# A change to a kernel

A Trainium2 kernel in raw Bass. Each change is traced through the code before it is run; then its result is given, and at the end why.

## The inputs

From the reference program:

~~~python
D_MODEL = 1024
BATCH = 1
SEQ = 2048
DEPTH = 1
CHUNK = 64
N_META = 16
HEAD_DIM = 64
N_Q_HEADS = 16
N_KV_HEADS = 2
Q_PER_KV = N_Q_HEADS // N_KV_HEADS
ATTN_WIDTH = N_Q_HEADS * HEAD_DIM
KV_WIDTH = N_KV_HEADS * HEAD_DIM
WINDOW = 128
WINDOW_CHUNKS = WINDOW // CHUNK
ROT_DIM = HEAD_DIM // 4
ROPE_THETA = 500000.0
POOL_WINDOWS = (2, 4, 8, 16)
N_POOL_GROUPS = len(POOL_WINDOWS)
POOL_WIDTH = D_MODEL
POOL_GROUP_DIM = POOL_WIDTH // N_POOL_GROUPS
MIX_WIDTH = ATTN_WIDTH + POOL_WIDTH
SPLIT_SIZES = (ATTN_WIDTH, KV_WIDTH, KV_WIDTH, ATTN_WIDTH, POOL_WIDTH, POOL_WIDTH)
IN_WIDTH = sum(SPLIT_SIZES)
SPLIT_POINTS = tuple(int(s) for s in np.cumsum(SPLIT_SIZES)[:-1])
EPS = 1e-6
NEG_INF = -1e30
kernel_name = "hymba_swa_sink_pool_hybrid"
_drawn_inputs = setup_inputs
def setup_inputs(seed: int = 0) -> dict:
    key = jax.random.key(seed)
    ks = jax.random.split(key, 9)
    f32 = jnp.float32
    x = jax.random.normal(ks[0], (BATCH, SEQ, D_MODEL), f32)
    meta_tokens = jax.random.normal(ks[1], (N_META, D_MODEL), f32)
    norm_gain = 1.0 + 0.02 * jax.random.normal(ks[2], (DEPTH, D_MODEL), f32)
    w_in = jax.random.normal(ks[3], (DEPTH, D_MODEL, IN_WIDTH), f32) * (D_MODEL ** -0.5)
    attn_sinks = jax.random.normal(ks[4], (DEPTH, N_Q_HEADS), f32)
    w_pool = jax.random.normal(ks[5], (DEPTH, N_POOL_GROUPS, POOL_GROUP_DIM, POOL_GROUP_DIM), f32) * (POOL_GROUP_DIM ** -0.5)
    pool_scale = 1.0 + 0.1 * jax.random.normal(ks[6], (DEPTH, POOL_WIDTH), f32)
    w_out = jax.random.normal(ks[7], (DEPTH, MIX_WIDTH, D_MODEL), f32) * (MIX_WIDTH ** -0.5)
    final_norm_gain = 1.0 + 0.02 * jax.random.normal(ks[8], (D_MODEL,), f32)
    return {"x": x, "meta_tokens": meta_tokens, "norm_gain": norm_gain, "w_in": w_in,
            "attn_sinks": attn_sinks, "w_pool": w_pool, "pool_scale": pool_scale,
            "w_out": w_out, "final_norm_gain": final_norm_gain}
def setup_inputs(seed=0):
    import zlib
    import numpy as np
    out = dict(_drawn_inputs(seed))
    spreads = {}
    factors = {'meta_tokens': 2.77, 'norm_gain': 5.472, 'attn_sinks': 8.0, 'final_norm_gain': 2.996}
    for name, (base, spread) in spreads.items():
        noise = np.random.default_rng([zlib.crc32(name.encode()), seed]).standard_normal(out[name].shape)
        drawn = base * np.exp(spread * noise) if base else spread * noise
        out[name] = jnp.asarray(drawn.astype(out[name].dtype))
    for name, factor in factors.items():
        out[name] = (out[name] * factor).astype(out[name].dtype)
    return out
~~~

## The kernel

This version passes the check below. Parts that the changes do not touch are left out, as marked.

~~~python
from contextlib import ExitStack
import numpy as np
import concourse.bass as bass
from concourse import mybir
F32 = mybir.dt.float32
F32R = mybir.dt.float32r
ACT = mybir.ActivationFunctionType
ALU = mybir.AluOpType
AXX = mybir.AxisListType.X
P = 128
D = 1024
KT = D // P
SEQ = 2048
META = 16
CH = 64
HD = 64
HALVES = 2
TOK = SEQ // HALVES
NTT = TOK // P
NCH = TOK // CH
TB = 512
NTB = TOK // TB
HT = 8
PT = 8
NG = 4
KEYS = META + 2 * CH
KPITCH = KEYS + META
META0 = 2 * CH
EPS = 1e-6
SCALE = HD ** -0.5
PRE = 32
A_TILES = 2 + 2 * HT
# ... lines 33 to 39 stand in the diff
BLOCKS = A_TILES + B_BLOCKS + C_BLOCKS
USES = A_TILES + B_BLOCKS
FREES = HT + 4 * NG
def build(nc, x, meta, wa, wb, wp, wo, gain_n, gain_f, consts, ident_d, rot, rot_meta, out):
    ctx = ExitStack()
    with ctx:
        base = 16512
        arena = ctx.enter_context(nc.sbuf_tensor("arena", [P, (229344 - base - 64) // 4], F32))
        cursor = [base]
        def at(offset, name, shape, dt=F32):
            return nc.alloc_sbuf_tensor_at(name, shape, dt, offset=offset)
        def place(name, shape, dt=F32):
            size = 4 * int(np.prod(shape[1:]))
            offset = cursor[0]
# ... lines 54 to 65 stand in the diff
        pll, _ = place("pll", [P, 2, TOK], F32R)
        cos_t = at(pool_at, "cos_t", [P, TOK])
        sin_t = at(pool_at + 4096, "sin_t", [P, TOK])
        gsh = at(pool_at, "gsh", [P, 2, TB], F32R)
        gsl = at(pool_at + 4096, "gsl", [P, 2, TB], F32R)
        gainn = at(pool_at + 8192, "gainn", [P, D])
        swapped = at(pool_at + 12288, "swapped", [P, TOK])
        r_at = cursor[0]
        pth, pth_at = place("pth", [P, 2, TB], F32R)
        ptl, _ = place("ptl", [P, 2, TB], F32R)
        probs = at(pth_at, "probs", [P, 4, 2 * KEYS])
        ptm, _ = place("ptm", [P, TB], F32R)
# ... lines 78 to 90 stand in the diff
        vl, _ = place("vl", [P, 4, HD], F32R)
        vmeta, _ = place("vmeta", [P, P], F32R)
        ident, _ = place("ident", [P, P])
        halo, _ = place("halo", [P, PT, META])
        zmh, _ = place("zmh", [P, KT, META], F32R)
# ... lines 96 to 106 stand in the diff
        kvmask, invw, negfirst = cst[:, 0:2], cst[:, 2:6], cst[:, 6:10]
# ... lines 108 to 113 stand in the diff
        ps = ctx.enter_context(nc.psum_tensor("ps", [P, 8, TB], F32))
        OB, SPARE, PB = 4, 5, (6, 7)
        def sem(name):
# ... lines 117 to 129 stand in the diff
        pb_free = [sem(f"pb_free{i}") for i in range(2)]
        rot_in, rot_sw, rot_mul, rot_done = sem("rot_in"), sem("rot_sw"), sem("rot_mul"), sem("rot_done")
        v_in, v_t, v_tok = sem("v_in"), sem("v_t"), sem("v_tok")
        vmm_r, vm_t, vm_hi, vm_done = sem("vmm_r"), sem("vm_t"), sem("vm_hi"), sem("vm_done")
        m_done, m_ev = sem("m_done"), sem("m_ev")
        km_sw, km_chain, km_done = sem("km_sw"), sem("km_chain"), sem("km_done")
        tanh_r = sem("tanh_r")
# ... lines 137 to 139 left out
        o_done, o_gate = sem("o_done"), sem("o_gate")
        qs_hi, qs_lo, ks_m, ks_hi, qs_ready = sem("qs_hi"), sem("qs_lo"), sem("ks_m"), sem("ks_hi"), sem("qs_ready")
        vw_hi, vw_lo = sem("vw_hi"), sem("vw_lo")
        u_in, u_sum, u_pool, u_hi, u_lo, u_halo = (sem("u_" + n) for n in ("in", "sum", "pool", "hi", "lo", "halo"))
        gs_hi, gs_lo = sem("gs_hi"), sem("gs_lo")
        c_done, h_add = sem("c_done"), sem("h_add")
        f_ssq, f_std, f_rstd, f_out = sem("f_ssq"), sem("f_std"), sem("f_rstd"), sem("f_out")
        zero_r = sem("zero_r")
        eps_r = sem("eps_r")
        psc_r = sem("psc_r")
        def block_a(h, a):
            return BLOCKS * h + a
        def block_b(h, g, r):
            return BLOCKS * h + A_TILES + GROUP_BLOCKS * g + r
        def block_c(h, tg, e):
            return BLOCKS * h + A_TILES + B_BLOCKS + C_STEPS * tg + e
        def use_a(h, a):
            return USES * h + a
        def use_b(h, g, r):
            return USES * h + A_TILES + GROUP_BLOCKS * g + r
        LAST_BLOCK = BLOCKS * HALVES - 1
# ... lines 161 to 166 stand in the diff
            elif h > 0:
                slot_free_c(eng, h - 1, TG, pos)
        def slot_free_c(eng, h, tg, e):
            if not isinstance(e, int) or e >= 2:
                eng.wait_ge(c_used, (TG * h + tg) * (C_STEPS - 1) + e - 1)
            elif tg == 0:
                eng.wait_ge(pb_done[1], USES * (h + 1) + e - 1)
            elif e == 0:
                eng.wait_ge(c_used, (TG * h + tg) * (C_STEPS - 1))
            else:
                eng.wait_ge(c_done, (TG * h + tg) * 2 * TPG)
        SMALL = 256
        def size_b(r):
            return SMALL if r >= 4 else 1024
# ... lines 181 to 224 stand in the diff
                def rotate(r, dst):
                    settle(pool)
                    pool.wait_ge(rot_sw, r + 1)
                    gp.tensor_tensor(rotsrc[:, :], rotsrc[:, :], cos_t[:, :], ALU.mult).then_inc(rot_mul, 1)
                    gp.tensor_tensor(swapped[:, :], swapped[:, :], sin_t[:, :], ALU.mult).then_inc(rot_mul, 1)
                    settle(pool)
# ... lines 231 to 236 left out
                if h == 0:
# ... lines 238 to 253 left out
                    for kv in range(2):
                        last = gp.tensor_tensor(vmm[:, META * kv:META * kv + META], vm[:, :], cst[:, kv:kv + 1].to_broadcast([P, META]), ALU.mult)
# ... lines 256 to 260 left out
                with pool.Fori(0, NCH // 2) as pair:
                    for slot in range(2):
# ... lines 263 to 271 left out
                        pool.wait_ge(ks_m, n + 1)
                        gp.tensor_copy(kh[:, :, keys], kmask[:, :, :]).then_inc(ks_hi, 1)
                        settle(pool)
                        pool.wait_ge(qs_hi, n + 1)
                        gp.tensor_tensor(ql[:, :].rearrange("p (j t) -> p j t", t=CH), qk[:, c, 1:1 + HT, :],
                                         qh[:, :].bitcast(F32).rearrange("p (j t) -> p j t", t=CH), ALU.subtract).then_inc(qs_lo, 1)
# ... lines 278 to 297 stand in the diff
            def split_hi(h, pos, slot, size=1024):
                if isinstance(pos, tuple):
                    b = block_c(h, *pos)
                    slot_free_c(act, h, *pos)
# ... lines 302 to 362 stand in the diff
                    act.wait_ge(vm_t, 1)
                    sc.activation(vmeta[0:32, :], ps[0:32, SPARE, 0:P], ACT.Copy)
                    sc.activation(vmeta[32:64, :], ps[0:32, SPARE, 0:P], ACT.Copy).then_inc(vm_hi, 1)
                def tanh(use, tb):
                    act.wait_ge(pb_done[tb], use + 1)
                    sc.activation(wsum[:, tb * TB:tb * TB + TB], ps[:, PB[tb], :], ACT.Tanh, scale=0.5).then_inc(tanh_r, 1)
# ... lines 369 to 374 left out
                with act.Fori(0, NG) as g:
                    for sub in range(4):
# ... lines 377 to 379 left out
                        for u in range(4):
                            for kv in range(2):
                                sc.activation(probs[:, u, kv * KEYS:kv * KEYS + KEYS], ps[:, u, kv * KEYS:kv * KEYS + KEYS], ACT.Exp,
                                              bias=negm[:, 2 * u + kv:2 * u + kv + 1], scale=SCALE,
# ... lines 384 to 404 left out
                        slot = sub % 2
# ... lines 406 to 410 left out
                        for kv in range(2):
                            sc.activation(pth[:, kv, :], ps[:, kv, :], ACT.Copy).then_inc(pt_hi, 1)
                        sc.activation(ptm[0:32, :], ps[0:32, 2, :], ACT.Copy).then_inc(pt_hi, 1)
                        sc.activation(ptm[64:96, :], ps[0:32, 2, :], ACT.Copy).then_inc(pt_hi, 1)
                        copy_out(1)
                    split_hi(h, A_TILES + GROUP_BLOCKS * g + 5, 1, SMALL)
                    split_hi(h, A_TILES + GROUP_BLOCKS * g + 6, 0)
# ... lines 418 to 461 stand in the diff
                ve.memset(small[:, 14 + tb:15 + tb], 0.0).then_inc(pb_free[tb], CREDIT)
            ve.memset(epst, EPS).then_inc(eps_r, 1)
            dve.wait_ge(const_in, 48)
# ... lines 465 to 503 stand in the diff
                    hold()
                    ve.stream_shuffle(swapped[:, :], rotsrc[:, :], SWAP).then_inc(rot_sw, 1)
# ... lines 506 to 520 stand in the diff
                    split_lo(block_a(h, 4 + 2 * j), 0)
                    for tb in range(NTB):
                        silu(gates[:, j, tb * TB:tb * TB + TB], use_a(h, 3 + 2 * j), (2 * HT + 2 * PT) * h + 2 * j + tb + 1, tb)
                with dve.Fori(0, NG) as g:
                    for sub in range(4):
                        n = NCH * h + 4 * g + sub
# ... lines 527 to 571 left out
                        slot = sub % 2
# ... lines 573 to 586 left out
                    for dt in range(2):
                        if dt == 1:
                            split_lo(block_b(h, g, 6), 0)
                        for tb in range(NTB):
                            dve.wait_ge(pb_done[tb], use_b(h, g, 4 + dt) + 1)
                            gt = gates[:, HT + 2 * g + dt, tb * TB:tb * TB + TB]
                            ve.scalar_tensor_tensor(gt, ps[:, PB[tb], :], stat[:, bass.ds(56 + 2 * g + dt, 1)], gt, ALU.mult, ALU.mult).then_inc(pb_free[tb], 1)
                def gated_lo(tg, e, slot):
# ... lines 595 to 637 stand in the diff
            def rhs_z(z, tb, k):
                return z[:, tb * (TB // P):(tb + 1) * (TB // P), k, :]
            def project(slot, tb, k0, k1):
                for k in range(k0, k1):
                    w_h, w_l = wh[:, slot, k * P:k * P + P], wl[:, slot, k * P:k * P + P]
                    te.matmul(ps[:, PB[tb], :], w_h, rhs_z(zh, tb, k), start=k == 0, stop=False)
                    te.matmul(ps[:, PB[tb], :], w_h, rhs_z(zl, tb, k), start=False, stop=False)
                    last = te.matmul(ps[:, PB[tb], :], w_l, rhs_z(zh, tb, k), start=False, stop=k == KT - 1)
                if k1 == KT:
                    last.then_inc(pb_done[tb], 1)
                return last
            def project_meta(slot):
                for k in range(KT):
                    w_h, w_l = wh[:, slot, k * P:k * P + P], wl[:, slot, k * P:k * P + P]
                    te.matmul(ps[:, SPARE, 0:META], w_h, zmh[:, k, :], start=k == 0, stop=False)
                    te.matmul(ps[:, SPARE, 0:META], w_h, zml[:, k, :], start=False, stop=False)
# ... lines 654 to 688 stand in the diff
                last.then_inc(v_t, 1)
                if h == 0:
                    pe.wait_ge(vmm_r, 1)
                    te.transpose(ps[0:32, SPARE, 0:P], vmm[:, :], ident[:, :]).then_inc(vm_t, 1)
                with pe.Fori(0, HT) as j:
                    tile_a(2 + 2 * j, 0, lambda tb: pe.wait_ge(pb_free[tb], FREES * h + j + CREDIT))
# ... lines 695 to 698 left out
                with pe.Fori(0, NG) as g:
                    for sub in range(4):
                        n = NCH * h + 4 * g + sub
                        slot = sub % 2
                        pe.wait_ge(qs_ready, n + 1)
                        for u in range(4):
# ... lines 705 to 709 left out
                            last = te.matmul(so, q_l, k_h, start=False, stop=True)
# ... lines 711 to 713 left out
                        def bank_free(tb):
                            if sub in (1, 2):
                                pe.wait_ge(u_in, 2 * (ut - 1) + tb + 1)
                            else:
                                pe.wait_ge(pb_free[tb], FREES * h + HT + 4 * g + sub // 3 + CREDIT)
# ... lines 719 to 757 left out
                    def step(e, slot, first=False, final=False):
                        pe.wait_ge(w_lo, block_c(h, tg, e) + 1)
                        pe.wait_ge(gs_lo, C_BLOCKS * h + C_STEPS * tg + e + 1)
                        for t in range(TPG):
                            g_h, g_l = gsh[:, slot, t * P:t * P + P], gsl[:, slot, t * P:t * P + P]
                            for dh in range(2):
                                if first and tg > 0:
                                    pe.wait_ge(h_add, 2 * (NTT * h + (tg - 1) * TPG + t) + dh + 1)
                                w_h, w_l = wh[:, slot, dh * TB:dh * TB + TB], wl[:, slot, dh * TB:dh * TB + TB]
                                co = ps[:, 2 * t + dh, :]
                                te.matmul(co, g_h, w_h, start=first, stop=False)
                                te.matmul(co, g_h, w_l, start=False, stop=False)
                                last = te.matmul(co, g_l, w_h, start=False, stop=final)
                                if final:
                                    last.then_inc(c_done, 1)
                        if not final:
                            last.then_inc(c_used, 1)
# ... lines 775 to 810 left out
    wa = tiles(cols)
# ... lines 812 to 815 left out
    wb = tiles(cols).reshape(NG, 4, P, KT * P)
    wp = np.ascontiguousarray(np.asarray(w_pool)[0].reshape(NG, 2, P, 2, P).transpose(0, 3, 2, 1, 4).reshape(NG, 2, P, 2 * P))
    rows = np.concatenate(pairs + [HT * P + np.arange(PT * P)])
    wo = np.ascontiguousarray(np.asarray(w_out)[0][rows].reshape(C_STEPS, P, D))
# ... lines 820 to 851 left out
~~~

## The check

Each version is built for the chip and then run in the instruction-level simulator with its race detector on. The run must end, and the outputs must be finite and agree with the reference within bounds. A version can fail by a data race, a semaphore race, a deadlock, NaN or inf, wrong values, a read of memory that it has not written, or a refusal by the build. The simulator fills memory that was never written with NaN and refuses most reads of bytes that still belong to an earlier tile.

## Change 1, to the kernel above

~~~diff
--- before.py
+++ after.py
@@ -33,7 +33,6 @@
 GROUP_BLOCKS = 6
 B_BLOCKS = NG * GROUP_BLOCKS
 C_STEPS = HT + PT
-MZ = 1
 TG = 2
 TPG = NTT // TG
 C_BLOCKS = TG * C_STEPS
@@ -54,12 +53,14 @@
             cursor[0] += (size + 31) // 32 * 32
             return at(offset, name, shape, dt), offset
         zh, zh_at = place("zh", [P, NTT, KT, P], F32R)
-        zl, _ = place("zl", [P, NTT, KT, P], F32R)
-        hbuf = at(zh_at, "hbuf", [P, NTT, D])
+        zl, zl_at = place("zl", [P, NTT, KT, P], F32R)
+        rows_in = [at(offset + 4 * TPG * D, name, [P, TPG, D]) for name, offset in (("rows0", zh_at), ("rows1", zl_at))]
         gates, g_at = place("gates", [P, HT, TOK])
+        rows = [rows_in[0], at(g_at, "rows1_out", [P, TPG, D])]
+        meta_rows = at(g_at, "meta_rows", [META, D])
         qk, qk_at = place("qk", [P, NCH, 1 + HT, CH])
         gates = at(g_at, "gates_all", [P, HT + PT, TOK])
-        wraw, _ = place("wraw", [P, 1024])
+        wraw, _ = place("wraw", [P, 2, 1024])
         wh, _ = place("wh", [P, 2, 1024], F32R)
         wl, _ = place("wl", [P, 2, 1024], F32R)
         plh, pool_at = place("plh", [P, 2, TOK], F32R)
@@ -78,13 +79,19 @@
         qh, _ = place("qh", [P, HT * CH], F32R)
         ql, _ = place("ql", [P, HT * CH], F32R)
         kmask, _ = place("kmask", [P, 2, CH])
+        km, _ = place("km", [P, META])
+        kms, _ = place("kms", [P, META])
+        kmm, _ = place("kmm", [P, 2, META])
+        vm, _ = place("vm", [P, META])
+        vmm, _ = place("vmm", [P, 2 * META])
+        assert cursor[0] <= r_at + 4 * 4096
         xr = at(r_at, "xr", [P, 4, D])
         cursor[0] = r_at + 4 * 4096
         ubuf, u_at = place("ubuf", [P, PRE + TOK])
         rotsrc = at(u_at, "rotsrc", [P, TOK])
-        gainf = at(u_at, "gainf", [P, D])
         wsum, _ = place("wsum", [P, META + TOK])
-        vtok, _ = place("vtok", [P, NTT, P])
+        vtok, vtok_at = place("vtok", [P, NTT, P])
+        gainf = at(vtok_at, "gainf", [P, D])
         kh, _ = place("kh", [P, 2, KPITCH], F32R)
         kl, _ = place("kl", [P, 2, KPITCH], F32R)
         vh, _ = place("vh", [P, 4, HD], F32R)
@@ -96,11 +103,6 @@
         zml, _ = place("zml", [P, KT, META], F32R)
         cst, _ = place("cst", [P, 32])
         rotm, _ = place("rotm", [P, 2, META])
-        km, _ = place("km", [P, META])
-        kms, _ = place("kms", [P, META])
-        kmm, _ = place("kmm", [P, 2, META])
-        vm, _ = place("vm", [P, META])
-        vmm, _ = place("vmm", [P, 2 * META])
         stat, _ = place("stat", [P, 72])
         small, _ = place("small", [P, 16])
         assert cursor[0] <= 229344, cursor[0]
@@ -108,6 +110,7 @@
         sinks, pscale = cst[:, 10:18], cst[:, 18:26]
         mx, negm, sarg, esink = (stat[:, 8 * i:8 * i + 8] for i in range(4))
         den, dsum, rden, pgate = (stat[:, 8 * i:8 * i + 8] for i in range(4, 8))
+        f_ss, f_sd, f_rs = (stat[:, 8 * i:8 * i + 4] for i in range(3))
         ssq, std, rstd = small[:, 0:4], small[:, 4:8], small[:, 8:12]
         epst = small[:, 12:13]
         nsinks = stat[:, 64:72]
@@ -117,13 +120,15 @@
             return ctx.enter_context(nc.semaphore(name))
         const_in = sem("const_in")
         meta_in = sem("meta_in")
-        gn_in = sem("gn_in")
+        gn_first, gn_in = sem("gn_first"), sem("gn_in")
         gf_in = sem("gf_in")
         rot_tab = sem("rot_tab")
+        x_first = [sem(f"x_first{i}") for i in range(4)]
         x_in = [sem(f"x_in{i}") for i in range(4)]
         res_in = sem("res_in")
-        w_in = sem("w_in")
-        out_done = sem("out_done")
+        w_in = [sem(f"w_in{i}") for i in range(2)]
+        out_done = [sem(f"out_done{i}") for i in range(TG)]
+        zm_step = sem("zm_step")
         z_ssq, z_std, z_rstd, z_norm, z_t, z_hi, z_lo = (sem("z_" + n) for n in ("ssq", "std", "rstd", "norm", "t", "hi", "lo"))
         w_hi, w_lo, c_used = sem("w_hi"), sem("w_lo"), sem("c_used")
         pb_done = [sem(f"pb_done{i}") for i in range(2)]
@@ -161,6 +166,8 @@
         CREDIT = 1
         def settle(eng):
             eng.wait_ge(const_in, 48)
+        def z_bank(t):
+            return 2 * (t % 3)
         def slot_free(eng, h, pos):
             if not isinstance(pos, int) or pos >= 2:
                 eng.wait_ge(pb_done[1], USES * h + pos - 1)
@@ -181,44 +188,58 @@
         block = ctx.enter_context(nc.Block())
         @block.sync
         def _(sp):
-            def load(b, src, size=1024, slot_first=False):
+            def load(b, slot, src, size=1024, slot_first=False):
                 if not slot_first:
-                    sp.wait_ge(w_lo, b)
-                sp.dma_start(wraw[:, 0:size], src).then_inc(w_in, 16)
+                    sp.wait_ge(w_lo, b - 1)
+                sp.dma_start(wraw[:, slot, 0:size], src).then_inc(w_in[slot], 16)
+            sp.dma_start(xr[:, 0, :], x[0, 0]).then_inc(x_first[0], 16)
+            sp.dma_start(gainn[:, :], gain_n).then_inc(gn_first, 16)
+            sp.dma_start(xr[:, 1, :], x[0, 1]).then_inc(x_first[1], 16)
+            load(0, 0, wa[0], slot_first=True)
+            for t in range(2, 4):
+                sp.dma_start(xr[:, t, :], x[0, t]).then_inc(x_first[t], 16)
+            load(1, 1, wa[1], slot_first=True)
             for h in range(HALVES):
-                load(block_a(h, 0), wa[0], slot_first=h == 0)
-                with sp.Fori(1, A_TILES) as a:
-                    load(block_a(h, a), wa[a])
+                if h > 0:
+                    for a in range(2):
+                        load(block_a(h, a), a, wa[a])
+                with sp.Fori(1, A_TILES // 2) as i:
+                    for slot in range(2):
+                        load(block_a(h, 2 * i + slot), slot, wa[2 * i + slot])
                 with sp.Fori(0, NG) as g:
                     for r in range(4):
-                        load(block_b(h, g, r), wb[g, r])
+                        load(block_b(h, g, r), r % 2, wb[g, r])
                     for r in range(2):
-                        load(block_b(h, g, 4 + r), wp[g, r], SMALL)
+                        load(block_b(h, g, 4 + r), r, wp[g, r], SMALL)
                 for tg in range(TG):
-                    with sp.Fori(0, C_STEPS) as e:
-                        load(block_c(h, tg, e), wo[e])
+                    with sp.Fori(0, C_STEPS // 2) as i:
+                        for slot in range(2):
+                            load(block_c(h, tg, 2 * i + slot), slot, wo[2 * i + slot])
         @block.gpsimd
         def _(pool):
             gp = nc.gpsimd
+            gp.dma_start(ident[:, :], ident_d).then_inc(const_in, 16)
             gp.dma_start(cst[:, :], consts).then_inc(const_in, 16)
-            gp.dma_start(ident[:, :], ident_d).then_inc(const_in, 16)
             gp.dma_start(rotm[:, :, :], rot_meta).then_inc(const_in, 16)
-            gp.dma_start(wsum[0:META, 0:D], meta).then_inc(meta_in, 16)
-            gp.dma_start(gainn[:, :], gain_n).then_inc(gn_in, 16)
-            for t in range(4):
-                gp.dma_start(xr[:, t, :], x[0, t]).then_inc(x_in[t], 16)
+            gp.dma_start(meta_rows[:, :], meta).then_inc(meta_in, 16)
             gp.memset(kh[:, :, :].bitcast(F32), 0.0).then_inc(zero_r, 1)
             gp.memset(kl[:, :, :].bitcast(F32), 0.0).then_inc(s_done, CREDIT)
             gp.memset(vh[:, :, :].bitcast(F32), 0.0).then_inc(o_gate, CREDIT)
             gp.memset(vl[:, :, :].bitcast(F32), 0.0).then_inc(o_done, CREDIT)
+            def store_rows(h, tg):
+                with pool.Fori(0, TPG) as t:
+                    pool.wait_ge(f_out, NTT * h + TPG * tg + t + 1)
+                    gp.dma_start(out[h, TPG * tg + t], rows[tg][:, t, :]).then_inc(out_done[tg], 16)
             for h in range(HALVES):
                 for t in range(4, NTT):
-                    pool.wait_ge(z_t, NTT * h + t - 4 + MZ + 1)
+                    pool.wait_ge(z_t, NTT * h + t - 4 + 1)
                     gp.dma_start(xr[:, t - 4, :], x[h, t]).then_inc(x_in[t - 4], 16)
                 if h > 0:
                     pool.wait_ge(c_done, 2 * NTT * h)
                 gp.dma_start(cos_t[:, :], rot[h, 0]).then_inc(rot_tab, 16)
                 gp.dma_start(sin_t[:, :], rot[h, 1]).then_inc(rot_tab, 16)
+                if h > 0:
+                    store_rows(h - 1, TG - 1)
                 pool.wait_ge(rot_tab, 32 * (h + 1))
                 if h == 0:
                     pool.wait_ge(const_in, 48)
@@ -278,20 +299,25 @@
                         settle(pool)
                         pool.wait_ge(ks_hi, n + 1)
                         gp.tensor_tensor(kl[:, :, keys], kmask[:, :, :], kh[:, :, keys].bitcast(F32), ALU.subtract).then_inc(qs_ready, 1)
-                pool.wait_ge(pb_done[1], USES * (h + 1) - 2)
-                gp.dma_start(hbuf[:, :, :], x[h].rearrange("t p d -> p t d")).then_inc(res_in, 16)
-                pool.wait_ge(u_lo, PT * (h + 1))
+                pool.wait_ge(vw_lo, NCH * (h + 1))
+                pool.wait_ge(pb_done[1], USES * (h + 1))
+                pool.wait_ge(o_done, NCH * (h + 1) + CREDIT)
                 gp.dma_start(gainf[:, :], gain_f).then_inc(gf_in, 16)
                 if h + 1 < HALVES:
-                    pool.wait_ge(pb_done[1], USES * (h + 1))
                     gp.dma_start(gainn[:, :], gain_n).then_inc(gn_in, 16)
-                    pool.wait_ge(o_done, NCH * (h + 1) + CREDIT)
-                    for t in range(4):
-                        gp.dma_start(xr[:, t, :], x[h + 1, t]).then_inc(x_in[t], 16)
-                with pool.Fori(0, NTT) as t:
-                    pool.wait_ge(f_out, NTT * h + t + 1)
-                    gp.dma_start(out[h, t], hbuf[:, t, :]).then_inc(out_done, 16)
-            pool.wait_ge(out_done, 16 * NTT * HALVES)
+                for tg in range(TG):
+                    for t in range(TPG):
+                        pool.wait_ge(c_used, (TG * h + tg) * (C_STEPS - 1) + 3 * t + 1)
+                        gp.dma_start(rows_in[tg][:, t, :], x[h, TPG * tg + t]).then_inc(res_in, 16)
+                        if tg == 0 and h + 1 < HALVES:
+                            pool.wait_ge(c_used, (TG * h + tg) * (C_STEPS - 1) + 3 * t + 2)
+                            gp.dma_start(xr[:, t, :], x[h + 1, t]).then_inc(x_in[t], 16)
+                        if tg == 1:
+                            pool.wait_ge(f_out, NTT * h + t + 1)
+                            gp.dma_start(out[h, t], rows[0][:, t, :]).then_inc(out_done[0], 16)
+            store_rows(HALVES - 1, TG - 1)
+            for tg in range(TG):
+                pool.wait_ge(out_done[tg], 16 * TPG * HALVES)
         @block.scalar
         def _(act):
             sc = nc.scalar
@@ -302,61 +328,86 @@
                 else:
                     b = BLOCKS * h + pos
                     slot_free(act, h, pos)
-                act.wait_ge(w_in, 16 * (b + 1))
-                sc.activation(wh[:, slot, 0:size], wraw[:, 0:size], ACT.Copy).then_inc(w_hi, 1)
+                act.wait_ge(w_in[slot], 8 * (b - slot + 2))
+                sc.activation(wh[:, slot, 0:size], wraw[:, slot, 0:size], ACT.Copy).then_inc(w_hi, 1)
             def square(src, junk, acc):
                 return sc.activation(junk, src, ACT.Square, scale=1.0 / 32.0, accum_out=acc)
-            split_hi(0, 0, 0)
-            act.wait_ge(meta_in, 16)
-            act.wait_ge(eps_r, 1)
-            square(wsum[0:META, 0:D], ps[0:META, 4:6, :].rearrange("p b n -> p (b n)"), ssq[0:META, 0:1]).then_inc(z_ssq, 1)
-            act.wait_ge(z_ssq, 1)
-            sc.activation(std[0:META, 0:1], ssq[0:META, 0:1], ACT.Sqrt, bias=epst[0:META]).then_inc(z_std, 1)
-            act.wait_ge(z_t, MZ)
-            sc.activation(zmh[:, :, :], ps[:, PB[0], 0:KT * META].rearrange("p (k t) -> p k t", t=META), ACT.Copy).then_inc(z_hi, 1)
+            def z_head(h, t):
+                if h == 0 and t < 4:
+                    act.wait_ge(x_first[t], 16)
+                else:
+                    act.wait_ge(x_in[t % 4], 16 * (2 * h + t // 4))
+                square(xr[:, t % 4, :], wsum[:, 0:D], ssq[:, t % 4:t % 4 + 1]).then_inc(z_ssq, 1)
+                act.wait_ge(z_ssq, NTT * h + t + 1)
+                sc.activation(std[:, t % 4:t % 4 + 1], ssq[:, t % 4:t % 4 + 1], ACT.Sqrt, bias=epst).then_inc(z_std, 1)
+            def z_tail(h, t):
+                act.wait_ge(z_t, NTT * h + t + 1)
+                sc.activation(zh[:, t, :, :].rearrange("p k t -> p (k t)"),
+                              ps[:, z_bank(t):z_bank(t) + 2, :].rearrange("p b n -> p (b n)"), ACT.Copy).then_inc(z_hi, 1)
+            def final_stats(h, t):
+                k = NTT * h + t
+                act.wait_ge(h_add, 2 * (k + 1))
+                square(rows[t // TPG][:, t % TPG, :], wsum[:, 0:D], f_ss[:, t % 4:t % 4 + 1]).then_inc(f_ssq, 1)
+                act.wait_ge(f_ssq, k + 1)
+                sc.activation(f_sd[:, t % 4:t % 4 + 1], f_ss[:, t % 4:t % 4 + 1], ACT.Sqrt, bias=epst).then_inc(f_std, 1)
             for h in range(HALVES):
-                def z_head(it, i):
-                    T = NTT * h + 4 * it + i + MZ
-                    act.wait_ge(x_in[i], 16 * (2 * h + it + 1))
-                    square(xr[:, i, :], ps[:, 4:6, :].rearrange("p b n -> p (b n)"), ssq[:, i:i + 1]).then_inc(z_ssq, 1)
-                    act.wait_ge(z_ssq, T + 1)
-                    sc.activation(std[:, i:i + 1], ssq[:, i:i + 1], ACT.Sqrt, bias=epst).then_inc(z_std, 1)
-                def z_tail(it, i):
-                    T = NTT * h + 4 * it + i + MZ
-                    act.wait_ge(z_t, T + 1)
-                    bank = 2 * (i % 2)
-                    sc.activation(zh[:, 4 * it + i, :, :].rearrange("p k t -> p (k t)"),
-                                  ps[:, bank:bank + 2, :].rearrange("p b n -> p (b n)"), ACT.Copy).then_inc(z_hi, 1)
-                if h > 0:
-                    act.wait_ge(out_done, 16 * NTT * h)
-                with act.Fori(0, 2) as it:
-                    z_head(it, 0)
-                    z_head(it, 1)
-                    z_tail(it, 0)
-                    z_head(it, 2)
-                    z_tail(it, 1)
-                    z_head(it, 3)
-                    z_tail(it, 2)
-                    z_tail(it, 3)
-                def to_rotary(h, a, r):
-                    for tb in range(NTB):
+                if h == 0:
+                    act.wait_ge(eps_r, 1)
+                    z_head(0, 0)
+                    z_head(0, 1)
+                    split_hi(0, 0, 0)
+                    z_tail(0, 0)
+                    z_head(0, 2)
+                    z_tail(0, 1)
+                    z_head(0, 3)
+                    act.wait_ge(meta_in, 16)
+                    square(meta_rows[:, :], wsum[0:META, 0:D], f_ss[0:META, 0:1]).then_inc(zm_step, 1)
+                    act.wait_ge(zm_step, 1)
+                    sc.activation(f_sd[0:META, 0:1], f_ss[0:META, 0:1], ACT.Sqrt, bias=epst[0:META]).then_inc(zm_step, 1)
+                    z_tail(0, 2)
+                    z_tail(0, 3)
+                    act.wait_ge(zm_step, 5)
+                    sc.activation(zmh[:, :, :], ps[:, PB[1], 0:KT * META].rearrange("p (k t) -> p k t", t=META), ACT.Copy).then_inc(zm_step, 1)
+                else:
+                    for t in range(4):
+                        z_tail(h, t)
+                def to_rotary(h, a, r, tbs=range(NTB)):
+                    for tb in tbs:
                         act.wait_ge(pb_done[tb], use_a(h, a) + 1)
                         if tb == 0 and not (isinstance(r, int) and r == 0):
                             act.wait_ge(rot_done, r)
                         i = sc.activation(rotsrc[:, tb * TB:tb * TB + TB], ps[:, PB[tb], :], ACT.Copy)
                         i.then_inc(rot_in, 1)
+                def copy_v(h, tb):
+                    act.wait_ge(pb_done[tb], use_a(h, 1) + 1)
+                    sc.activation(wsum[:, tb * TB:tb * TB + TB], ps[:, PB[tb], :], ACT.Copy).then_inc(v_in, 1)
+                z_head(h, 4)
+                z_head(h, 5)
                 split_hi(h, 1, 1)
-                to_rotary(h, 0, (1 + HT) * h)
+                to_rotary(h, 0, (1 + HT) * h, [0])
+                if h > 0:
+                    act.wait_ge(out_done[0], 16 * TPG * h)
+                z_tail(h, 4)
+                z_head(h, 6)
+                z_tail(h, 5)
+                z_head(h, 7)
+                if h > 0:
+                    for t in range(TPG, NTT):
+                        final_stats(h - 1, t)
+                copy_v(h, 0)
+                z_tail(h, 6)
+                z_tail(h, 7)
+                to_rotary(h, 0, (1 + HT) * h, [1])
+                split_hi(h, 2, 0)
                 if h == 0:
                     act.wait_ge(m_done, 1)
                     sc.activation(km[:, :], ps[:, SPARE, 0:META], ACT.Copy).then_inc(m_ev, 1)
-                split_hi(h, 2, 0)
-                for tb in range(NTB):
-                    act.wait_ge(pb_done[tb], use_a(h, 1) + 1)
-                    sc.activation(wsum[:, tb * TB:tb * TB + TB], ps[:, PB[tb], :], ACT.Copy).then_inc(v_in, 1)
+                copy_v(h, 1)
                 if h == 0:
                     act.wait_ge(m_done, 2)
                     sc.activation(vm[:, :], ps[:, SPARE, 0:META], ACT.Copy).then_inc(m_ev, 1)
+                else:
+                    act.wait_ge(f_out, NTT * h)
                 act.wait_ge(v_t, h + 1)
                 sc.activation(vtok[:, :, :].rearrange("p m f -> p (m f)"), ps[:, 0:2, :].rearrange("p b n -> p (b n)"), ACT.Copy).then_inc(v_tok, 1)
                 if h == 0:
@@ -418,44 +469,39 @@
                 def gated_hi(tg, e, slot):
                     slot_free_c(act, h, tg, e)
                     sc.activation(gsh[:, slot, :], gates[:, e, tg * TB:tg * TB + TB], ACT.Copy).then_inc(gs_hi, 1)
-                def final_stats(t):
-                    k = NTT * h + t
-                    act.wait_ge(h_add, 2 * (k + 1))
-                    square(hbuf[:, t, :], wsum[:, 0:D], ssq[:, t % 4:t % 4 + 1]).then_inc(f_ssq, 1)
-                    act.wait_ge(f_ssq, k + 1)
-                    sc.activation(std[:, t % 4:t % 4 + 1], ssq[:, t % 4:t % 4 + 1], ACT.Sqrt, bias=epst).then_inc(f_std, 1)
                 act.wait_ge(o_gate, NCH * (h + 1) + CREDIT)
                 act.wait_ge(pb_free[0], FREES * (h + 1) + CREDIT)
                 act.wait_ge(pb_free[1], FREES * (h + 1) + CREDIT)
                 gated_hi(0, 0, 0)
                 for tg in range(TG):
+                    last_group = h + 1 == HALVES and tg + 1 == TG
                     def step(e, slot):
                         split_hi(h, (tg, e + 1), 1 - slot)
                         gated_hi(tg, e + 1, 1 - slot)
-                    step(0, 0)
-                    if tg > 0:
-                        for t in range(TPG):
-                            final_stats((tg - 1) * TPG + t)
-                    step(1, 1)
-                    with act.Fori(1, C_STEPS // 2 - 1) as i:
+                    peeled = 2 if tg == 0 else 8
+                    for e in range(peeled):
+                        step(e, e % 2)
+                        if tg > 0 and e < 4:
+                            final_stats(h, e)
+                        elif tg > 0 and h + 1 < HALVES:
+                            z_head(h + 1, e - 4)
+                    with act.Fori(peeled // 2, C_STEPS // 2 - 1) as i:
                         step(2 * i, 0)
                         step(2 * i + 1, 1)
                     step(C_STEPS - 2, 0)
-                    if block_c(h, tg, C_STEPS - 1) < LAST_BLOCK:
-                        if tg + 1 < TG:
-                            split_hi(h, (tg + 1, 0), 0)
-                        else:
-                            split_hi(h + 1, 0, 0)
                     if tg + 1 < TG:
+                        split_hi(h, (tg + 1, 0), 0)
                         gated_hi(tg + 1, 0, 0)
-                for t in range(TPG):
-                    final_stats((TG - 1) * TPG + t)
+                    elif not last_group:
+                        split_hi(h + 1, 0, 0)
+            for t in range(TPG, NTT):
+                final_stats(HALVES - 1, t)
         @block.vector
         def _(dve):
             ve = nc.vector
             def split_lo(b, slot, size=1024):
                 dve.wait_ge(w_hi, b + 1)
-                ve.tensor_tensor(wl[:, slot, 0:size], wraw[:, 0:size], wh[:, slot, 0:size].bitcast(F32), ALU.subtract).then_inc(w_lo, 1)
+                ve.tensor_tensor(wl[:, slot, 0:size], wraw[:, slot, 0:size], wh[:, slot, 0:size].bitcast(F32), ALU.subtract).then_inc(w_lo, 1)
             def hold():
                 ve.memset(small[:, 13:14], 0.0)
             for tb in range(NTB):
@@ -465,39 +511,45 @@
             ve.tensor_scalar(pgate, pscale, 0.5, None, ALU.mult).then_inc(psc_r, 1)
             ve.tensor_scalar(nsinks, sinks, -1.0, None, ALU.mult).then_inc(psc_r, 1)
             dve.wait_ge(psc_r, 2)
+            def z_head(h, t):
+                i = t % 4
+                dve.wait_ge(z_std, NTT * h + t + 1)
+                ve.reciprocal(rstd[:, i:i + 1], std[:, i:i + 1]).then_inc(z_rstd, 1)
+                dve.wait_ge(z_rstd, NTT * h + t + 1)
+                ve.scalar_tensor_tensor(xr[:, i, :], xr[:, i, :], rstd[:, i:i + 1], gainn[:, :], ALU.mult, ALU.mult).then_inc(z_norm, 1)
+            def z_tail(h, t):
+                dve.wait_ge(z_hi, NTT * h + t + 1)
+                ve.tensor_tensor(zl[:, t, :, :].rearrange("p k t -> p (k t)"),
+                                 ps[:, z_bank(t):z_bank(t) + 2, :].rearrange("p b n -> p (b n)"),
+                                 zh[:, t, :, :].rearrange("p k t -> p (k t)").bitcast(F32), ALU.subtract).then_inc(z_lo, 1)
+            def final_rows(h, t):
+                k = NTT * h + t
+                i = t % 4
+                dve.wait_ge(f_std, k + 1)
+                ve.reciprocal(f_rs[:, i:i + 1], f_sd[:, i:i + 1]).then_inc(f_rstd, 1)
+                dve.wait_ge(f_rstd, k + 1)
+                row = rows[t // TPG][:, t % TPG, :]
+                ve.scalar_tensor_tensor(row, row, f_rs[:, i:i + 1], gainf[:, :], ALU.mult, ALU.mult).then_inc(f_out, 1)
+            dve.wait_ge(gn_first, 16)
+            z_head(0, 0)
+            z_head(0, 1)
             split_lo(0, 0)
-            dve.wait_ge(z_std, 1)
-            dve.wait_ge(gn_in, 16)
-            ve.reciprocal(rstd[0:META, 0:1], std[0:META, 0:1]).then_inc(z_rstd, 1)
-            dve.wait_ge(z_rstd, 1)
-            ve.scalar_tensor_tensor(wsum[0:META, 0:D], wsum[0:META, 0:D], rstd[0:META, 0:1], gainn[0:META, :], ALU.mult, ALU.mult).then_inc(z_norm, 1)
-            dve.wait_ge(z_hi, 1)
-            ve.tensor_tensor(zml[:, :, :], ps[:, PB[0], 0:KT * META].rearrange("p (k t) -> p k t", t=META), zmh[:, :, :].bitcast(F32), ALU.subtract).then_inc(z_lo, 1)
+            z_tail(0, 0)
+            z_head(0, 2)
+            z_tail(0, 1)
+            z_head(0, 3)
+            dve.wait_ge(zm_step, 2)
+            ve.reciprocal(f_rs[0:META, 0:1], f_sd[0:META, 0:1]).then_inc(zm_step, 1)
+            dve.wait_ge(zm_step, 3)
+            ve.scalar_tensor_tensor(meta_rows[:, :], meta_rows[:, :], f_rs[0:META, 0:1], gainn[0:META, :], ALU.mult, ALU.mult).then_inc(zm_step, 1)
+            z_tail(0, 2)
+            z_tail(0, 3)
+            dve.wait_ge(zm_step, 6)
+            ve.tensor_tensor(zml[:, :, :], ps[:, PB[1], 0:KT * META].rearrange("p (k t) -> p k t", t=META), zmh[:, :, :].bitcast(F32), ALU.subtract).then_inc(zm_step, 1)
             for h in range(HALVES):
                 if h > 0:
-                    dve.wait_ge(gn_in, 16 * (h + 1))
-                def z_head(it, i):
-                    T = NTT * h + 4 * it + i + MZ
-                    dve.wait_ge(z_std, T + 1)
-                    ve.reciprocal(rstd[:, i:i + 1], std[:, i:i + 1]).then_inc(z_rstd, 1)
-                    dve.wait_ge(z_rstd, T + 1)
-                    ve.scalar_tensor_tensor(xr[:, i, :], xr[:, i, :], rstd[:, i:i + 1], gainn[:, :], ALU.mult, ALU.mult).then_inc(z_norm, 1)
-                def z_tail(it, i):
-                    T = NTT * h + 4 * it + i + MZ
-                    dve.wait_ge(z_hi, T + 1)
-                    bank = 2 * (i % 2)
-                    ve.tensor_tensor(zl[:, 4 * it + i, :, :].rearrange("p k t -> p (k t)"),
-                                     ps[:, bank:bank + 2, :].rearrange("p b n -> p (b n)"),
-                                     zh[:, 4 * it + i, :, :].rearrange("p k t -> p (k t)").bitcast(F32), ALU.subtract).then_inc(z_lo, 1)
-                with dve.Fori(0, 2) as it:
-                    z_head(it, 0)
-                    z_head(it, 1)
-                    z_tail(it, 0)
-                    z_head(it, 2)
-                    z_tail(it, 1)
-                    z_head(it, 3)
-                    z_tail(it, 2)
-                    z_tail(it, 3)
+                    for t in range(4):
+                        z_tail(h, t)
                 SWAP = [(i + 8) % 16 if i < 16 else i for i in range(32)]
                 def swap(r):
                     dve.wait_ge(rot_in, 2 * r + 2)
@@ -506,15 +558,28 @@
                 def silu(dst, use, count, tb):
                     dve.wait_ge(tanh_r, count)
                     ve.scalar_tensor_tensor(dst, wsum[:, tb * TB:tb * TB + TB], 1.0, ps[:, PB[tb], :], ALU.add, ALU.mult).then_inc(pb_free[tb], 1)
+                z_head(h, 4)
+                z_head(h, 5)
                 split_lo(block_a(h, 1), 1)
+                z_tail(h, 4)
+                z_head(h, 6)
+                z_tail(h, 5)
+                z_head(h, 7)
+                z_tail(h, 6)
+                z_tail(h, 7)
+                split_lo(block_a(h, 2), 0)
                 swap((1 + HT) * h)
+                if h > 0:
+                    for t in range(TPG, NTT):
+                        final_rows(h - 1, t)
                 if h == 0:
                     dve.wait_ge(m_ev, 1)
                     ve.stream_shuffle(kms[:, :], km[:, :], SWAP).then_inc(km_sw, 1)
-                split_lo(block_a(h, 2), 0)
                 if h == 0:
                     dve.wait_ge(vm_hi, 1)
                     ve.tensor_tensor(vmeta[64:96, :], ps[0:32, SPARE, 0:P], vmeta[0:32, :].bitcast(F32), ALU.subtract).then_inc(vm_done, 1)
+                else:
+                    dve.wait_ge(out_done[1], 16 * TPG * h)
                 with dve.Fori(0, HT) as j:
                     split_lo(block_a(h, 3 + 2 * j), 1)
                     swap((1 + HT) * h + 1 + j)
@@ -595,43 +660,43 @@
                     b = C_BLOCKS * h + C_STEPS * tg + e
                     dve.wait_ge(gs_hi, b + 1)
                     ve.tensor_tensor(gsl[:, slot, :], gates[:, e, tg * TB:tg * TB + TB], gsh[:, slot, :].bitcast(F32), ALU.subtract).then_inc(gs_lo, 1)
-                def add_rows(tg):
-                    for t in range(TPG):
-                        for dh in range(2):
-                            k = NTT * h + tg * TPG + t
-                            dve.wait_ge(c_done, 2 * k + dh + 1)
-                            hs = hbuf[:, tg * TPG + t, dh * TB:dh * TB + TB]
-                            ve.tensor_tensor(hs, ps[:, 2 * t + dh, :], hs, ALU.add).then_inc(h_add, 1)
-                def final_rows(t):
-                    k = NTT * h + t
-                    dve.wait_ge(f_std, k + 1)
-                    ve.reciprocal(rstd[:, t % 4:t % 4 + 1], std[:, t % 4:t % 4 + 1]).then_inc(f_rstd, 1)
-                    dve.wait_ge(f_rstd, k + 1)
-                    ve.scalar_tensor_tensor(hbuf[:, t, :], hbuf[:, t, :], rstd[:, t % 4:t % 4 + 1], gainf[:, :], ALU.mult, ALU.mult).then_inc(f_out, 1)
+                def add_rows(tg, t):
+                    for dh in range(2):
+                        k = NTT * h + tg * TPG + t
+                        dve.wait_ge(c_done, 2 * k + dh + 1)
+                        part = slice(dh * TB, dh * TB + TB)
+                        ve.tensor_tensor(rows[tg][:, t, part], ps[:, 2 * t + dh, :], rows_in[tg][:, t, part], ALU.add).then_inc(h_add, 1)
                 gated_lo(0, 0, 0)
                 for tg in range(TG):
+                    last_group = h + 1 == HALVES and tg + 1 == TG
                     def step(e, slot):
                         split_lo(block_c(h, tg, e) + 1, 1 - slot)
                         gated_lo(tg, e + 1, 1 - slot)
-                    step(0, 0)
-                    if tg == 0:
-                        dve.wait_ge(res_in, 16 * (h + 1))
-                        dve.wait_ge(gf_in, 16 * (h + 1))
-                    else:
-                        for t in range(TPG):
-                            final_rows((tg - 1) * TPG + t)
-                    step(1, 1)
-                    with dve.Fori(1, C_STEPS // 2 - 1) as i:
+                    peeled = 2 if tg == 0 else 8
+                    for e in range(peeled):
+                        step(e, e % 2)
+                        if tg > 0 and e == 0:
+                            dve.wait_ge(gf_in, 16 * (h + 1))
+                        if tg > 0 and e == 4 and h + 1 < HALVES:
+                            dve.wait_ge(gn_in, 16 * (h + 1))
+                        if tg > 0 and e < 4:
+                            final_rows(h, e)
+                        elif tg > 0 and h + 1 < HALVES:
+                            z_head(h + 1, e - 4)
+                    with dve.Fori(peeled // 2, C_STEPS // 2 - 1) as i:
                         step(2 * i, 0)
                         step(2 * i + 1, 1)
                     step(C_STEPS - 2, 0)
-                    if block_c(h, tg, C_STEPS - 1) < LAST_BLOCK:
+                    if not last_group:
                         split_lo(block_c(h, tg, C_STEPS - 1) + 1, 0)
                     if tg + 1 < TG:
                         gated_lo(tg + 1, 0, 0)
-                    add_rows(tg)
-                for t in range(TPG):
-                    final_rows((TG - 1) * TPG + t)
+                    dve.wait_ge(res_in, 16 * (NTT * h + TPG * (tg + 1)))
+                    for t in range(TPG):
+                        add_rows(tg, t)
+                        if last_group and t > 0:
+                            final_rows(h, TPG + t - 1)
+            final_rows(HALVES - 1, NTT - 1)
         @block.tensor
         def _(pe):
             te = nc.tensor
@@ -654,35 +719,52 @@
                     last = te.matmul(ps[:, SPARE, 0:META], w_l, zmh[:, k, :], start=False, stop=k == KT - 1)
                 last.then_inc(m_done, 1)
                 return last
+            def z_transpose(h, t):
+                pe.wait_ge(z_norm, NTT * h + t + 1)
+                if t >= 3:
+                    pe.wait_ge(z_lo, NTT * h + t - 2)
+                elif h > 0:
+                    pe.wait_ge(h_add, 2 * (NTT * h - TPG + t + 1))
+                for k in range(KT):
+                    last = te.transpose(ps[:, z_bank(t) + k // 4, (k % 4) * P:(k % 4) * P + P], xr[:, t % 4, k * P:k * P + P], ident[:, :])
+                last.then_inc(z_t, 1)
             pe.wait_ge(const_in, 48)
-            pe.wait_ge(z_norm, 1)
-            for k in range(KT):
-                last = te.transpose(ps[:, PB[0], k * META:k * META + META], wsum[0:META, k * P:k * P + P], ident[0:META, 0:META])
-            last.then_inc(z_t, 1)
             for h in range(HALVES):
-                if h > 0:
+                for t in range(4):
+                    z_transpose(h, t)
+                if h == 0:
+                    pe.wait_ge(zm_step, 4)
+                    for k in range(KT):
+                        last = te.transpose(ps[:, PB[1], k * META:k * META + META], meta_rows[:, k * P:k * P + P], ident[0:META, 0:META])
+                    last.then_inc(zm_step, 1)
+                else:
                     pe.wait_ge(h_add, 2 * NTT * h)
-                with pe.Fori(0, 2) as it:
-                    for i in range(4):
-                        T = NTT * h + 4 * it + i + MZ
-                        pe.wait_ge(z_norm, T + 1)
-                        pe.wait_ge(z_lo, T - (i > 0))
-                        for k in range(KT):
-                            last = te.transpose(ps[:, 2 * (i % 2) + k // 4, (k % 4) * P:(k % 4) * P + P], xr[:, i, k * P:k * P + P], ident[:, :])
-                        last.then_inc(z_t, 1)
-                def tile_a(a, slot, bank_free=None, meta_too=False):
+                def tile_a(a, slot, bank_free):
                     pe.wait_ge(w_lo, block_a(h, a) + 1)
                     for tb in range(NTB):
-                        if bank_free:
-                            bank_free(tb)
+                        bank_free(tb)
                         project(slot, tb, 0, KT)
-                        if tb == 0 and meta_too:
-                            if a == 1:
-                                pe.wait_ge(m_ev, 1)
-                            project_meta(slot)
-                pe.wait_ge(z_lo, NTT * (h + 1) + MZ)
-                tile_a(0, 0, None, h == 0)
-                tile_a(1, 1, lambda tb: pe.wait_ge(rot_in, 2 * (1 + HT) * h + tb + 1), h == 0)
+                pe.wait_ge(w_lo, block_a(h, 0) + 1)
+                pe.wait_ge(z_lo, NTT * h + 4)
+                project(0, 0, 0, KT)
+                z_transpose(h, 4)
+                z_transpose(h, 5)
+                pe.wait_ge(w_lo, block_a(h, 1) + 1)
+                pe.wait_ge(rot_in, 2 * (1 + HT) * h + 1)
+                project(1, 0, 0, KT)
+                z_transpose(h, 6)
+                z_transpose(h, 7)
+                pe.wait_ge(z_lo, NTT * (h + 1))
+                if h == 0:
+                    pe.wait_ge(zm_step, 7)
+                project(0, 1, 0, KT)
+                if h == 0:
+                    project_meta(0)
+                pe.wait_ge(rot_in, 2 * (1 + HT) * h + 2)
+                project(1, 1, 0, KT)
+                if h == 0:
+                    pe.wait_ge(m_ev, 1)
+                    project_meta(1)
                 pe.wait_ge(v_in, 2 * (h + 1))
                 for m in range(NTT):
                     last = te.transpose(ps[:, m // 4, (m % 4) * P:(m % 4) * P + P], wsum[:, m * P:m * P + P], ident[:, :])
~~~

### Trace

1. The diff, in order.
 - `MZ` goes.
 - `hbuf` becomes `rows_in` (over `zh`, `zl`) and `rows` (over `zh`, `gates`). `meta_rows` sits on `gates`, and `wraw` gets two slots.
 - `km`, `kms`, `kmm`, `vm`, `vmm` move under `xr`; `gainf` moves onto `vtok`.
 - `f_ss`, `f_sd`, `f_rs` are carved from `stat`.
 - `gn_first`, `x_first`, `zm_step` are new; `w_in` and `out_done` become lists.
 - `z_bank(t) = 2*(t%3)` gives bank pairs 0-1, 2-3, 4-5.
 - Sync: loads alternate slots and wait `w_lo >= b - 1`.
 - Pool: residual loads, early `xr` reloads, stores per token group.
 - ScalarE and VectorE: norm tiles 4 to 7 are woven into A tiles 0 and 1; the final norm is deferred.
 - TensorE: `project(0,0)`, `project(1,0)`, `project(0,1)`, `project_meta(0)`, `project(1,1)`, `project_meta(1)` replace two `tile_a` calls.

2. SBUF space. Does the extra `wraw` slot fit?
 - 16512 + `zh`, `zl`, `gates` 98304 = 114816; `qk` 36864 gives 151680; `wraw`, `wh`, `wl` 24576 gives 176256.
 - `plh`, `pll` 16384 gives 192640; the `r_at` region 16384 gives 209024.
 - `ubuf` 4224, `wsum` 4160, `vtok` 4096 give 221504; `kh`, `kl` 2560 and `vh`, `vl` 2048 give 226112.
 - `vmeta`, `ident`, `halo`, `zmh`, `zml` 2560 give 228672; `cst`, `rotm`, `stat`, `small` 608 give 229280.
 - The limit is 229344, so 64 bytes remain. Inside `r_at`: 4096 + 4096 + 2048 + 2048 + 2048 + 512 + 448 = 15296, below 16384. Both asserts hold.

3. Weight counts. `act.wait_ge(w_in[slot], 8 * (b - slot + 2))` gives 16 for b=0 and for b=1 in slot 1, and 32 for b=2. Per half there are 18 + 24 + 32 blocks and every group is even, so slot parity equals b parity. The load of b=2 waits `w_lo >= 1`, which is the VectorE read of block 0. `wraw` reuse is closed.

4. Start-up order, deadlock question.
 - TensorE transposes tiles 0, 1, 2 into banks 0-5; tile 3 waits `z_lo >= 1`.
 - ScalarE does heads 0 and 1, `split_hi(0,0,0)`, tail 0. VectorE follows in the same order, so `z_lo` reaches 1.
 - `zm_step` goes 1 (square), 2 (sqrt), 3 (reciprocal), 4 (scaled rows), 5 (transposes), 6 (`zmh`), 7 (`zml`). Each increment is preceded by a wait for its predecessor.
 - Tile 4 waits `z_lo >= 2` and tile 7 waits `z_lo >= 5`. Their `xr` reloads wait `z_t >= t - 3`.
 No cycle appears here.

5. Banks in the woven part. Project banks are 6 and 7. Meta transposes use bank 7, and `project(0, 1, ...)` follows `zm_step >= 7`. Bank 6 is reused by `project(1, 0, ...)` after `rot_in >= 1`, which is the ScalarE copy out. Bank 5 (`SPARE`) gets `project_meta` after `z_lo >= 8`, so tile 5 has been read. These close.

6. Weight slot 0 between A tiles 0 and 2, half 0. Who guards `wh[:, 0, :]` until its last reader?
 - The readers on TensorE are now `project(0, 0, 0, KT)`, `project(0, 1, 0, KT)`, and then `if h == 0: project_meta(0)`. The last one reads `wh[:, 0, ...]` and `wl[:, 0, ...]` over 24 matmuls.
 - `project(0, 1, ...)` ends with `last.then_inc(pb_done[tb], 1)`, making `pb_done[1]` 1 before `project_meta(0)` runs.
 - The next writer is `split_hi(h, 2, 0)`. `slot_free(act, 0, 2)` waits `pb_done[1] >= 0 + 2 - 1 = 1`, and its load wait is `w_in[0] >= 32`.
 - In the old `tile_a` the meta projection sat after tb 0 and before tb 1. The `pb_done[1]` increment then followed it in TensorE order, and the Trainium skill's tensor engine page states matmuls complete in program order. The new order puts it after the increment.

7. Does some other wait cover it?
 - ScalarE runs `to_rotary(..., [1])`, which waits `pb_done[1] >= 1`, then `split_hi(h, 2, 0)`, and only then `act.wait_ge(m_done, 1)`. Formerly that `m_done` wait and the `km` copy stood ahead of `split_hi(h, 2, 0)`. The move drops this second guard too.
 - The load of block 2 waits `w_lo >= 1`, a VectorE event from long before. No wait of ScalarE ahead of the write depends on `m_done` or a later TensorE event.
 - With `pb_done[1]` at 1, ScalarE copies 512 columns into `rotsrc`, then writes all 1024 columns of `wh` slot 0. TensorE is meanwhile inside, or entering, its 24 meta matmuls. Nothing orders the two.
 - `split_lo(block_a(h, 2), 0)` on VectorE waits only `w_hi >= 3` and rewrites `wl` slot 0, which the same matmuls read. A second unordered pair follows.

8. Slot 1 for comparison: `project_meta(1)` follows `project(1, 1, ...)`, while the write for A tile 3 waits `pb_done[1] >= 2`. The ScalarE wait `m_done >= 2` for `vm` precedes that split in its stream, so slot 1 is ordered. Half 1 has no meta projection, so its slot 0 is also ordered.

9. Remaining places, briefly.
 - `gainf` on `vtok` is loaded after `vw_lo`, `pb_done[1]` and `o_done` reach the half's end. The readers of `vtok` are partly in omitted lines, so that stays open.
 - `xr` for half 1 loads after `o_done`, when `probs`, `pth` and `qh` are finished. In half 0, `km` is written after `m_done >= 1`, behind `z_lo >= 8`, so `xr` has been read.
 - `rows_in[0]` over `zh` loads after `pb_done[1] >= USES*(h+1)`, behind the last projection of the half. `rows[1]` over `gates` slots 0-3 is written after all `c_done` of group 1's tile. VectorE itself read those gates earlier, and `gsh` copies precede them through `gs_hi`.
 - In half 1, `gates` is rewritten after `out_done[1] >= 64`.

10. Forecast: the unordered pair of steps 6 and 7 lies in half 0, near the start, and does not depend on omitted code. No deadlock or build refusal was found ahead of it. If the write lands early the meta keys would also be wrong, but the race detector should report the overlap first. A data race on `wh`/`wl` slot 0 is the expected failure.

Verdict before the run: it fails with a data race (chance of passing: 4 in 100).

### Result

The version failed with a data race.

~~~text
RaceCondition: Single-core race (core 0)
WRITE(wh_59) without proper synchronization with prior op READ(wh_59) which is PE instruction #146, but this WRITE is only synchronized with PE instructions through #144.
Prior Instruction I-3295 :  PE Matmult out=[dt.float32@ps_set+2560:[[4096, 128], [1, 16]]] in=[dt.float32r@zml_95_set:[[128, 128], [1, 16]], dt.float32r@wh_59_set:[[2048, 128], [1, 128]]] start_tensor_calc=False stop_tensor_calc=False tile_size=(128, 128) tile_position=(0, 0) 
Current Instruction I-828 : ACT Activation wait:S[w_in0]>=32 out=[dt.float32r@wh_59_set:[[2048, 128], [1, 1024]]] in=[dt.float32@wraw_58_set:[[2048, 128], [1, 1024]], 0, 1, 0] func=ActivationFunctionType.Copy  update:S[w_hi]++1
~~~

## Trying a fix

Steps 6 and 7 found it: the write is `split_hi(h, 2, 0)`, shown by `w_in0>=32`, and the unordered read, PE instruction #146, is in `project_meta(0)`, as `zml` shows. ScalarE is covered only through #144. The repair puts the `m_done` wait first again.

~~~diff
--- before.py
+++ after.py
@@ -399,8 +399,8 @@
                 z_tail(h, 7)
                 to_rotary(h, 0, (1 + HT) * h, [1])
-                split_hi(h, 2, 0)
                 if h == 0:
                     act.wait_ge(m_done, 1)
                     sc.activation(km[:, :], ps[:, SPARE, 0:META], ACT.Copy).then_inc(m_ev, 1)
+                split_hi(h, 2, 0)
                 copy_v(h, 1)
                 if h == 0:
~~~

`m_done >= 1` follows the last meta matmul on slot 0, so the `wh` write is ordered, and the `wl` write follows through `w_hi >= 3`. TensorE reaches `project_meta(0)` without needing block 2, so no cycle arises. Slot 1 keeps its `m_done >= 2` wait, and space and counts are unchanged. The remaining risk is a later overlap hidden by this early stop, in left-out lines or the deferred norm. Chance of passing: 82 in 100.

The patched version passed the check.

The run confirms that the reported race is gone and that no second fault lay behind it in this check; the patched version was not run on a chip. The patch cures the fault by ordering the write after its readers. It gives up the early `split_hi(h, 2, 0)` in half 0 alone. That slot 1 "keeps its `m_done >= 2` wait" is a likely reading: the split for A tile 3 is left out.

## Why change 1 failed

The rule, from the Trainium skill's architecture page, is that engines run in parallel, ordered only by semaphores, and unsynchronised access to the same memory is a real hazard. Before the change two things protected `wh` slot 0: `project_meta` ran before tb 1's projection, and the `m_done` wait stood before the split. The change moved both. A chip could therefore feed wrong weights to the meta keys (not run).

The trace in hindsight. The forecast was right, and steps 6 and 7 decided it; both hold. The `wl` pair of step 7 is not named by the message; the patched version orders it through `m_done`, then `w_hi`. Step 9 overstates one wait: in `add_rows` the first half row of each tile in `rows[1]` waits only for `2 * k + 1`, not for both `c_done` counts of the tile; the gates in slots 0-3 have been read by then, so its conclusion stands. Step 8's slot 1 ordering rests partly on left-out ScalarE lines, since the split for A tile 3 is not printed. Step 9 left the `vtok` readers open; the patched version's pass shows no race there in the simulator, for this run.

To carry over. When reads of a buffer are moved behind the instruction whose semaphore frees that buffer, look for another wait ahead of the next write that covers them, and check whether the same change moved that wait too.
